# Two-stream, two-layer trunk with RG-LRU, HGRN and S5 mixers plus MLP

A Trainium2 kernel in Tile, and a series of changes to it. Each change is traced through the code, then its result is given.

Two token streams, a with 528 tokens and b with 272, pass through two layers with features on the partitions and tokens along the free dimension. Weights and activations are split into a high and a low part, and `product` adds three matmuls per 128-row block into one PSUM tile, which a vector or scalar instruction evacuates. `mix` runs the RG-LRU, HGRN and S5 steps in the order of `ORDER` and parks their outputs in DRAM; `mix_out` and `mlp` then apply the output projection and the feed-forward block. Each `phase` opens one SBUF pool per tag with a fixed number of slots, stream a on the left side and stream b on the right, so that work of one stream can fill gaps of the other. The order between engines comes from the recorded accesses to each tile, and slots of a tag are taken in code order.

## The inputs

The reference program's inputs, by name, type and shape:

~~~text
x_prompt: float32 [1, 512, 1024]
x_sample: float32 [1, 256, 1024]
meta_tokens: float32 [16, 1024]
norm_mix: float32 [2, 1024]
w_in: float32 [2, 1024, 2944]
conv_w: float32 [2, 4, 384]
conv_b: float32 [2, 384]
rg_wr: float32 [2, 2, 6, 64, 64]
rg_br: float32 [2, 2, 384]
rg_wi: float32 [2, 2, 6, 64, 64]
rg_bi: float32 [2, 2, 384]
rg_lambda: float32 [2, 2, 384]
hgrn_lb_logits: float32 [2, 2, 384]
s5_a_re: float32 [2, 2, 16, 64]
s5_a_im: float32 [2, 2, 16, 64]
s5_log_dt: float32 [2, 2, 16]
s5_b_re: float32 [2, 2, 16, 64, 16]
s5_b_im: float32 [2, 2, 16, 64, 16]
s5_c_re: float32 [2, 2, 16, 16, 64]
s5_c_im: float32 [2, 2, 16, 16, 64]
s5_d: float32 [2, 256]
s5_glu_w: float32 [2, 256, 256]
s5_glu_b: float32 [2, 256]
mix_gain: float32 [2, 1024]
w_out: float32 [2, 1024, 1024]
norm_mlp: float32 [2, 1024]
w_up: float32 [2, 1024, 4096]
w_down: float32 [2, 4096, 1024]
norm_final: float32 [1024]
~~~

## The kernel

This version passes the check below. Parts that the changes do not touch are left out, as marked.

~~~python
import math
from contextlib import ExitStack, contextmanager
import numpy as np
import concourse.bass as bass
import concourse.tile as tile
from concourse import mybir
F32 = mybir.dt.float32
F32R = mybir.dt.float32r
BF16 = mybir.dt.bfloat16
I32 = mybir.dt.int32
AF = mybir.ActivationFunctionType
ALU = mybir.AluOpType
MULT, ADD, SUB = ALU.mult, ALU.add, ALU.subtract
D = 1024
KD = 8
META = 16
L = 2
DFF = 4096
DIN = 2944
EPS = 1e-6
NTB = 66
XA, GA, XQ, XI, XFF, XFB, XG, XU = 0, 384, 768, 1152, 1536, 1920, 2304, 2688
TWO_PI = 2 * math.pi
MAGIC = 12582912.0
# ... lines 25 to 27 left out
GELU_C = 0.044715
ORDER = "hi0 hc0 ri0 rc0 gh0 hf0 hi1 hc1 ri1 rc1 gh1 hf1 hi2 hc2 ri2 rc2 gh2 hf2 si0 sc0 si1 sc1 sf fA fB fC"
def ap(t, off, dims):
    a = t[:] if not isinstance(t, bass.AP) else t
    return bass.AP(a.tensor, a.offset + off, [list(a.ap[0])] + [list(d) for d in dims])
def flat(a):
    names = " ".join("abcdefg"[: len(a.shape) - 1])
    return a.rearrange(f"p {names} -> p ({names})") if len(a.shape) > 2 else a
class Shared:
    def __init__(self, ctx, tc, ins, outs):
        self.tc, self.nc = tc, tc.nc
        self.ins, self.outs = ins, outs
        pool = lambda n, **k: ctx.enter_context(tc.tile_pool(name=n, bufs=1, **k))
        self.cp = pool("c")
        self.dp = pool("dr", space=bass.MemoryType.DRAM)
        self.pp = pool("ps", space=bass.MemoryType.PSUM)
        self.banks = dict(amm=2, bmm=2, hb=2, rb=2)
        self.n = 0
        self.pc = {}
class Stream:
    def __init__(self, ctx, g, name, side, x, y, nx):
        self.g, self.name, self.side = g, name, side
        self.xin, self.yout, self.nx = x, y, nx
        self.T = META + 128 * nx
        self.NC, self.NCH = 2 * nx, self.T // 8
        self.CH = [META + 64 * k for k in range(self.NC)]
        self.halves = tuple((c, min(256 + META * (c == 0), self.T - c), c) for c in range(0, self.T, 256 + META)[: nx // 2]) if nx > 2 else ((0, self.T, 0),)
        self.halves_last = tuple((META + c, 256, c) for c in range(0, self.T - META, 256))
        self.wp = ctx.enter_context(self.tc.tile_pool(name=name + "_w", bufs=1))
        self.op = ctx.enter_context(self.tc.tile_pool(name=name + "_o", bufs=1))
        self.ready = {}
    def __getattr__(self, k):
        return getattr(self.g, k)
    @contextmanager
    def phase(self, name, tags, tmp, bank):
        with ExitStack() as st:
            was = [getattr(self, k, None) for k in ("gp", "tags", "tmp", "bank")]
            self.gp = {t: st.enter_context(self.tc.tile_pool(name=f"{self.name}{name}_{t}", bufs=1, side=self.side, reuse_waits="tile")) for t in tags}
            self.tags, self.tmp, self.bank = tags, tmp, bank
            yield
            self.gp, self.tags, self.tmp, self.bank = was
    def _t(self, pool, shape, dt, tag, bufs):
        self.g.n += 1
        return pool.tile(list(shape), dt, tag=tag, name=f"{tag}_{self.g.n}", bufs=bufs)
    def c(self, shape, tag, dt=F32):
        return self._t(self.cp, shape, dt, tag, 1)
    def t(self, tag, shape=None, dt=F32):
        tag = tag or self.tmp
        shape = shape or (128, self.T)
        assert math.prod(shape[1:]) <= self.tags[tag][0], (tag, shape)
        return self._t(self.gp[tag], shape, dt, tag, self.tags[tag][1])
    def s(self, shape=None, dt=F32):
        return self.t(None, shape, dt)
    @contextmanager
    def using(self, tmp, bank):
        was = self.tmp, self.bank
        self.tmp, self.bank = tmp, bank
        yield
        self.tmp, self.bank = was
    def ps(self, tag=None):
        tag = tag or self.bank
        if tag == "mm":
            tag = self.name + tag
        return self._t(self.pp, (128, 512), F32, tag, self.banks[tag])
    def dram(self, shape, tag):
        return self._t(self.dp, shape, F32, tag, 1)
    def buffers(self):
        self.pbd = self.c((128, self.NC, 2, 64), self.name + "pbd")
        self.nc.gpsimd.memset(flat(self.pbd[:]), 0.0)
        self.hdr = [self.dram((128, self.T), f"{self.name}h{k}") for k in range(KD)]
        self.ydr = [self.dram((128, self.T), f"{self.name}y{k}") for k in range(KD)]
    def setup(self):
        nc, g = self.nc, self.g
        ident = g.ident = self.c((128, 128), "ident")
        nc.vector.memset(ident[:], 1.0)
        nc.gpsimd.affine_select(out=ident[:], in_=ident[:], pattern=[[-1, 128]], compare_op=ALU.is_equal, fill=0.0, base=0, channel_multiplier=1)
        g.ones = self.c((128, 1), "ones")
        nc.vector.memset(self.ones[:], 1.0)
        g.bones = self.c((128, 128), "bones")
        nc.vector.memset(self.bones[:], 0.0)
        for h in range(2):
            nc.vector.memset(self.bones[h * 64 : h * 64 + 64, h * 64 : h * 64 + 64], 1.0)
        g.zb = self.c((1, 2), "zb", BF16)
        nc.vector.memset(self.zb[:], 0.0)
        g.consts = {}
        for n, v in (("eps", EPS), ("eps4", 4 * EPS), ("eps16", 16 * EPS), ("halfpi", math.pi / 2)):
            self.consts[n] = t = self.c((128, 1), "k_" + n)
            nc.vector.memset(t[:], v)
        a, b = self.s((128, 64), I32), self.s((128, 64), I32)
        nc.gpsimd.iota(a[:], pattern=[[0, 64]], base=0, channel_multiplier=1)
        nc.gpsimd.iota(b[:], pattern=[[1, 64]], base=0, channel_multiplier=0)
        nc.vector.tensor_scalar(out=a[:], in0=a[:], scalar1=63, scalar2=None, op0=ALU.bitwise_and)
        nc.vector.tensor_tensor(out=a[:], in0=a[:], in1=b[:], op=ALU.bitwise_xor)
        g.masks = {}
        for m in (1, 2, 4, 8, 16, 32):
            mk = self.c((128, 64), f"mk{m}", I32)
            nc.vector.tensor_scalar(out=b[:], in0=a[:], scalar1=2 * m - 0.5, scalar2=None, op0=ALU.is_lt)
            nc.vector.tensor_scalar(out=mk[:], in0=a[:], scalar1=m - 0.5, scalar2=None, op0=ALU.is_gt)
            nc.vector.tensor_tensor(out=mk[:], in0=mk[:], in1=b[:], op=MULT)
            self.masks[m] = mk
        g.eye2 = self.c((32, 16), "eye2")
        nc.vector.tensor_tensor(out=self.eye2[:], in0=ident[0:32, 0:16], in1=ident[0:32, 16:32], op=ADD)
        g.sdr = [
            dict(E=self.dram((4, 2, 128, 2, 2, 128), f"E{l}"), F=self.dram((4, 2, 128, 2, 2, 128), f"F{l}"), W=self.dram((8, 32, 240), f"W{l}"), TB=self.dram((8, 128, 2, 2, NTB), f"TB{l}"), r8=self.c((128, 16), f"r8{l}"))
            for l in range(L)
        ]
    def params(self):
        nc, g, ident = self.nc, self.g, self.ident
        I = self.ins
# ... lines 137 to 144 left out
        r = self.s((16, 32))
        nc.sync.dma_start(r[:], I["s5_d"].rearrange("l (gp x) -> (l gp) x", x=32))
        ps = self.ps()
        nc.tensor.transpose(ps[0:32, 0:16], r[:], ident[0:16, 0:16])
# ... lines 149 to 153 left out
        for g2 in range(2):
            nc.sync.dma_start(ld[g2 : g2 + 1, :], I["s5_log_dt"].rearrange("l d (gp g2) -> g2 (l d gp)", g2=2)[g2 : g2 + 1])
        ps = self.ps()
        nc.tensor.matmul(ps[:, 0:32], sel[:], ld[:], start=True, stop=True)
# ... lines 158 to 196 left out
        for n in ("rg_br", "rg_bi", "s5_glu_b"):
            a = self.pc[n]
            self.half[n] = t = self.c((128, a.shape[1]), "h_" + n)
            nc.vector.tensor_scalar(out=t[:], in0=a, scalar1=0.5, scalar2=None, op0=MULT)
    def gate_weights(self, l, i):
        gw = self.t("gw", (128, 2, 2, 128))
        self.nc.gpsimd.memset(flat(gw[:]), 0.0)
        for g, n in ((0, "rg_wr"), (1, "rg_wi")):
            for par in range(2):
                r = slice(par * 64, par * 64 + 64)
                self.nc.sync.dma_start(gw[r, :, g, r], self.ins[n][l, :, 2 * i + par].rearrange("d k j -> k d j"))
        return gw
    def columns(self, n, group, q=None):
        nc = self.nc
# ... lines 211 to 213 left out
        for name, pat in group:
            a = self.ins[name]
            a = a.rearrange("l d (gp g2) p -> (l d gp) (g2 p)", g2=2) if pat is None else a.rearrange(pat, p=128)
            (q or nc.sync).dma_start(r[off : off + a.shape[0], :], a)
            where[name] = (off, a.shape[0])
            off += a.shape[0]
        ps = self.ps()
        nc.tensor.transpose(ps[:, 0:off], r[0:off, :], self.ident[0:off, 0:off])
        col = self.c((128, off), f"pc{n}")
        nc.scalar.activation(col[:], ps[:, 0:off], AF.Copy)
        for name, (o, w) in where.items():
            self.pc[name] = col[:, o : o + w]
    def load(self, first):
        nc, T = self.nc, self.T
        src = [(self.ins["meta_tokens"], META)]
        src += [(self.xin[0, i * 128 : i * 128 + 128], 128) for i in range(self.nx)]
        xs = []
        for a, n in src:
            xs.append((self.t("x", (n, D)), n))
            nc.sync.dma_start(xs[-1][0][:], a)
            if len(xs) == 3:
                self.fetch("w_in", 0, XFF)
        if first:
            first.columns(2, [("norm_mix", "l (k p) -> (l k) p")], nc.scalar)
        gain = self.pc["norm_mix"]
        h = [self.t("h") for _ in range(KD)]
        self.x = [(self._t(self.op, (128, T), F32R, f"xh{k}", 1), self._t(self.op, (128, T), F32R, f"xl{k}", 1)) for k in range(KD)]
        stat = [self.ps("hb") for _ in self.halves]
        sq = self.c((128, 8), self.name + "sq")
        for b, (c0, w, _) in enumerate(self.halves):
            sl = slice(c0, c0 + w)
            parts = ((0, 1, 2), (3, 4))[b]
            o = 0
            for i in parts:
                x, n = xs[i]
                junk = self.t("m", (n, D))
                nc.scalar.activation(junk[:], x[:], AF.Square, accum_out=sq[0:n, i : i + 1])
                nc.tensor.matmul(stat[b][:, o : o + n], ap(sq[0:n], i, [[0, 128]]), self.ident[0:n, 0:n], start=True, stop=True)
                o += n
            for k in range(KD):
                ps = self.ps("mm")
                o = 0
                for i in parts:
                    x, n = xs[i]
                    nc.tensor.transpose(ps[:, o : o + n], x[:, k * 128 : k * 128 + 128], self.ident[0:n, 0:n])
                    o += n
                gk = gain[:, k : k + 1]
                hi, lo = self.x[k]
                nc.scalar.activation(hi[:, sl], ps[:, 0:w], AF.Copy, scale=gk)
                nc.vector.scalar_tensor_tensor(out=lo[:, sl], in0=ps[:, 0:w], scalar=gk, in1=hi[:, sl].bitcast(F32), op0=MULT, op1=SUB)
                (nc.vector.tensor_copy, nc.scalar.copy)[k % 2](h[k][:, sl], ps[:, 0:w])
        if first:
            first.params()
        self.r1 = self._t(self.op, (128, T), F32, "r1", 1)
        self.rstd([(x[:, 0:w], c0, w) for x, (c0, w, _) in zip(stat, self.halves)], 1.0 / D, "eps", out=self.r1)
        for k in range(KD):
            nc.sync.dma_start(self.hdr[k][:], h[k][:])
    def final(self, m, t):
# ... lines 272 to 277 left out
        self.done.append(t)
        was, self.sq = self.sq, self.s((128, n))
        nc.scalar.activation(self.sq[:], t[:], AF.Square)
        if 0 < m < KD - 1:
            nc.gpsimd.tensor_tensor(out=self.sq[:], in0=self.sq[:], in1=was[:], op=ADD)
        def turn(i, b):
            ps = self.ps("hb")
            for k in range(4):
                nc.tensor.transpose(ps[:, k * 128 : k * 128 + 128], self.done[4 * b + k][:, i * 128 : i * 128 + 128], self.ident[:])
            return ps
        def put(i, b, o):
            (nc.sync, nc.scalar)[b].dma_start(self.yout[0, i * 128 : i * 128 + 128, b * 512 : b * 512 + 512], o[:])
# ... lines 290 to 294 left out
        if m == KD - 1:
            ps = self.ps("rb")
            for i in range(nt):
                for j, q in enumerate((was, self.sq)):
                    nc.tensor.matmul(ps[:, i : i + 1], q[:, i * 128 : i * 128 + 128], self.ones[:, 0:1], start=(j == 0), stop=(j == 1))
            st = self.t("t", (128, nt))
# ... lines 301 to 303 left out
            for i in range(nt):
# ... lines 305 to 310 left out
                put(i, 1, o)
    def split(self, k, y, gain, rs=None, n=None):
        nc, n = self.nc, n or self.T
        hi = self._t(self.op, (128, n), F32R, f"xh{k}", 1)
        lo = self._t(self.op, (128, n), F32R, f"xl{k}", 1)
        if rs is None:
            nc.scalar.activation(hi[:], y[:], AF.Copy, scale=gain)
            nc.vector.scalar_tensor_tensor(out=lo[:], in0=y[:], scalar=gain, in1=hi[:].bitcast(F32), op0=MULT, op1=SUB)
        else:
            nc.vector.scalar_tensor_tensor(out=y[:], in0=y[:], scalar=gain, in1=rs[:], op0=MULT, op1=MULT)
            nc.scalar.activation(hi[:], y[:], AF.Copy)
            nc.gpsimd.tensor_tensor(out=lo[:], in0=y[:], in1=hi[:].bitcast(F32), op=SUB)
        return hi, lo
    def sumsq(self, ys):
        nc = self.nc
        acc = None
        for y in ys:
            q = self.s()
            nc.scalar.activation(q[:], y[:], AF.Square)
            if acc is not None:
                nc.gpsimd.tensor_tensor(out=q[:], in0=q[:], in1=acc[:], op=ADD)
            acc = q
        return self.total(acc, self.halves)
    def total(self, acc, parts, w=None):
        out = []
        for c0, n, _ in parts:
            ps = self.ps()
            self.nc.tensor.matmul(ps[:, 0:n], ap(self.ones, 0, [[0, 128]]) if w is None else w[:], acc[:, c0 : c0 + n], start=True, stop=True)
            out.append((ps[:, 0:n], c0, n))
        return out
    def rstd(self, pss, scale, eps, out=None):
        r = out or self.s()
        for ps, c0, n in pss:
            self.nc.scalar.activation(r[:, c0 : c0 + n], ps, AF.Ln, scale=scale, bias=self.consts[eps][:])
        self.nc.scalar.activation(r[:], r[:], AF.Exp, scale=-0.5)
        return r
    def wsplit(self, raw):
        hi = self._t(self.wp, raw.shape, F32R, "wh", 2)
        lo = self._t(self.wp, raw.shape, F32R, "wl", 2)
        self.nc.scalar.activation(hi[:], raw, AF.Copy)
        self.nc.gpsimd.tensor_tensor(out=lo[:], in0=raw, in1=hi[:].bitcast(F32), op=SUB)
        return hi, lo
    def raw(self, shape):
        return self._t(self.wp, shape, F32, "wr", 2)
    def product(self, w, xs, halves, evac):
        nc = self.nc
        for b, (c0, n, o) in enumerate(halves):
            ps = self.ps("mm")
            last = len(xs) - 1
            for k, (xh, xl) in enumerate(xs):
                wh, wl = w[k]
                nc.tensor.matmul(ps[:, 0:n], wh, xh[:, c0 : c0 + n], start=(k == 0), stop=False)
                nc.tensor.matmul(ps[:, 0:n], wh, xl[:, c0 : c0 + n], start=False, stop=False)
                nc.tensor.matmul(ps[:, 0:n], wl, xh[:, c0 : c0 + n], start=False, stop=(k == last))
            evac(b, ps[:, 0:n])
    def fetch(self, name, l, c):
        key = name, l, c
        if key not in self.ready:
            raw = self.raw((128, KD, 128))
            self.nc.sync.dma_start(raw[:], self.ins[name][l].rearrange("(k p) f -> p k f", p=128)[:, :, c : c + 128])
            hi, lo = self.wsplit(raw[:])
            self.ready[key] = [(hi[:, k], lo[:, k]) for k in range(KD)]
        return self.ready[key]
    def project(self, l, cols, evacs):
        for c, ev in zip(cols, evacs):
            self.product(self.fetch("w_in", l, c), self.x, self.halves, ev)
    def scaled(self, out):
        def ev(b, ps):
            c0, n, _ = self.halves[b]
            sl = slice(c0, c0 + n)
            self.nc.vector.tensor_tensor(out=out[:, sl], in0=ps, in1=self.r1[:, sl], op=MULT)
        return ev
    def gelu(self, x):
        nc = self.nc
        u = self.s()
        nc.scalar.activation(u[:], x[:], AF.Square)
        nc.vector.scalar_tensor_tensor(out=u[:], in0=u[:], scalar=1.0 / GELU_C, in1=x[:], op0=ADD, op1=MULT)
        nc.scalar.activation(u[:], u[:], AF.Tanh, scale=math.sqrt(2.0 / math.pi) * GELU_C)
        nc.vector.scalar_tensor_tensor(out=x[:], in0=u[:], scalar=1.0, in1=x[:], op0=ADD, op1=MULT)
    def rglru_in(self, l, i):
        nc, T = self.nc, self.T
        xp = self.s((128, T + 3))
        for c0, n in ((0, 2), (T + 2, 1)):
            nc.gpsimd.memset(xp[:, c0 : c0 + n], 0.0)
        gw = self.gate_weights(l, i)
        def ev(b, ps):
            c0, n, _ = self.halves[b]
            nc.vector.tensor_tensor(out=xp[:, c0 + 2 : c0 + 2 + n], in0=ps, in1=self.r1[:, c0 : c0 + n], op=MULT)
        g = self.s()
        self.project(l, (XA + 128 * i, GA + 128 * i), (ev, self.scaled(g)))
        return xp, g, gw
    def rglru(self, l, i, xp, g, gw):
        nc, W = self.nc, self.T
        cw = lambda j: self.pc["conv_w"][:, (l * 4 + j) * 3 + i : (l * 4 + j) * 3 + i + 1]
        xc = self.s()
        nc.scalar.activation(xc[:], xp[:, 0:W], AF.Identity, scale=cw(0), bias=self.pc["conv_b"][:, l * 3 + i : l * 3 + i + 1])
# ... lines 407 to 409 left out
        for d in range(2):
            c = (l * 2 + d) * 3 + i
            col = lambda t: t[:, c : c + 1]
            t = [self.s((128, W)) for _ in range(2)]
            for gi, b in ((0, "rg_br"), (1, "rg_bi")):
                for c0, n, _ in self.halves:
                    ps = self.ps()
                    nc.tensor.matmul(ps[:, 0:n], gw[:, d, gi], xc[:, c0 : c0 + n], start=True, stop=True)
                    nc.scalar.activation(t[gi][:, c0 : c0 + n], ps[:, 0:n], AF.Tanh, scale=0.5, bias=col(self.half[b]))
            a, q = self.s((128, W)), self.s((128, W))
# ... lines 420 to 426 left out
        self.gelu(g)
        hs = []
        for d in range(2):
            (a, q), t = aq[d], ts[d]
            with self.tc.issue_after(before.ins):
                nc.scalar.activation(q[:], q[:], AF.Sqrt)
            nc.vector.tensor_tensor(out=q[:], in0=q[:], in1=t[1][:], op=MULT)
# ... lines 434 to 436 left out
            else:
                rev = lambda x: ap(x, W - 1, [[-1, W]])
                nc.vector.tensor_tensor_scan(out=rev(hh), data0=rev(a), data1=rev(q), initial=0.0, op0=MULT, op1=ADD)
            hs.append(hh)
        nc.gpsimd.tensor_tensor(out=hs[0][:], in0=hs[0][:], in1=hs[1][:], op=ADD)
        nc.vector.tensor_tensor(out=g[:], in0=g[:], in1=hs[0][:], op=MULT)
# ... lines 443 to 458 left out
    def to_tokens(self, src, dst, dstm):
        nc, w = self.nc, 128 * self.nx
        ps = self.ps()
        for k in range(self.nx):
            nc.tensor.transpose(ps[:, k * 128 : k * 128 + 128], src[:, META + 128 * k : META + 128 * k + 128], self.ident[:])
        pm, o = (ps, w) if w < 512 else (None, 0)
        if dstm is not None:
            pm = pm or self.ps()
            nc.tensor.transpose(pm[0:META, o : o + 128], src[:, 0:META], self.ident[:])
        nc.scalar.activation(flat(dst[:]), ps[:, 0:w], AF.Copy)
        if dstm is not None:
            nc.scalar.activation(dstm[:], pm[0:META, o : o + 128], AF.Copy)
# ... lines 471 to 488 left out
    def hgrn(self, l, FP, K2, Q, V):
# ... lines 490 to 492 left out
        K = self.s()
# ... lines 494 to 496 left out
        QF = self.t("hd", (128, 2, T))
# ... lines 498 to 515 left out
        SB = self.t("hd", (128, 2, n, 64))
# ... lines 517 to 543 left out
        O = self.s()
# ... lines 545 to 572 left out
    def hgrn_gate(self, l, i):
        nc = self.nc
        g, t = self.s(), self.s()
        self.project(l, [XG + 128 * i], [self.scaled(g)])
        nc.scalar.activation(t[:], g[:], AF.Tanh, scale=0.5)
        nc.vector.scalar_tensor_tensor(out=g[:], in0=t[:], scalar=1.0, in1=g[:], op0=ADD, op1=MULT)
        return g
    def s5_setup(self, l):
# ... lines 581 to 585 left out
        BRI = self.s((128, 2, 16, 16))
# ... lines 587 to 590 left out
        def sm(w):
            if pools[1] + w > 576:
                pools[:] = [self.s((128, 576)), 0]
            pools[1] += w
            return pools[0][:, pools[1] - w : pools[1]]
        def cmul(o, a, b, t, tt=tt):
            tt(out=t[0], in0=a[1], in1=b[1], op=MULT)
            tt(out=t[1], in0=a[0], in1=b[1], op=MULT)
            tt(out=o[1], in0=a[1], in1=b[0], op=MULT)
            tt(out=o[0], in0=a[0], in1=b[0], op=MULT)
            tt(out=o[0], in0=o[0], in1=t[0], op=SUB)
            tt(out=o[1], in0=o[1], in1=t[1], op=ADD)
# ... lines 603 to 618 left out
        PW = self.s((128, 2, 16, 9))
# ... lines 620 to 677 left out
        CL = self.s((128, 4, 2, 64))
# ... lines 679 to 684 left out
        BD = [self.s((128, 2, 8, 32)) for _ in range(2)]
# ... lines 686 to 691 left out
        CT = self.s((128, 4, 128))
# ... lines 693 to 696 left out
        for qd in range(4):
            pt = self.ps()
            for d in range(2):
                g0 = 8 * d + 2 * qd
                pwr = lambda ri, n0, st, n: ap(PW, ri * 144 + g0 * 9 + n0, [[9, 2], [st, n], [0, 16]])
                EN, tE = self.s((128, 2, 2, 8, 16)), self.s((128, 2, 2, 8, 16))
                p = [pwr(i, 7 * d, 1 - 2 * d, 8) for i in range(2)]
# ... lines 704 to 713 left out
                ET = self.s((128, 2, 2, 128))
# ... lines 715 to 730 left out
    def s5_in(self, l, ft):
        x = self.s()
        self.project(l, [XU + 128 * ft], [self.scaled(x)])
        return x
    def s5(self, l, ft, XUt):
        nc, dr, N = self.nc, self.sdr[l], self.NCH
        tt = nc.vector.tensor_tensor
        ng = min(4, self.tags[self.tmp][0] // 128)
        X = [self.s((N, ng, 8, 16)) for _ in range(8 // ng)]
        for b in range(2):
# ... lines 741 to 745 left out
        ZT = [self.s((N, ng, 8, 16)) for _ in range(8 // ng)]
        for gq in range(4):
            gp = ft * 4 + gq
            UT, TB = self.s((128, 256)), self.s((128, 2, 2, NTB))
            TT = UT[:].rearrange("p (g f) -> p g f", g=2)
            U = self.t("su", (128, 2, N))
            if ng == 4:
                E, F = (self.s((128, 2, 2, 128)) for _ in range(2))
                e, f = ([x[:, d] for d in range(2)] for x in (E, F))
                nc.sync.dma_start(flat(E[:]).rearrange("p (d x) -> p d x", d=2), dr["E"][gp // 2, :, :, gp % 2].rearrange("d p r f -> p d (r f)"))
            else:
                e, f = ([self.s((128, 2, 128)) for _ in range(2)] for _ in range(2))
                for d in range(2):
                    nc.sync.dma_start(flat(e[d][:]), dr["E"][gp // 2, d, :, gp % 2].rearrange("p r f -> p (r f)"))
            ps = self.ps()
            for g2 in range(2):
                g = gq * 2 + g2
                nc.tensor.transpose(ps[:, g2 * N : g2 * N + N], flat(X[g // ng][:, g % ng]), self.ident[0:N, 0:N])
            nc.scalar.activation(flat(U[:]), ps[:, 0 : 2 * N], AF.Copy)
            nc.sync.dma_start(flat(TB[:]), flat(dr["TB"][gp]))
            if ng == 4:
                nc.sync.dma_start(flat(F[:]).rearrange("p (d x) -> p d x", d=2), dr["F"][gp // 2, :, :, gp % 2].rearrange("d p r f -> p d (r f)"))
            else:
                for d in range(2):
                    nc.sync.dma_start(flat(f[d][:]), dr["F"][gp // 2, d, :, gp % 2].rearrange("p r f -> p (r f)"))
            w = dr["W"][gp]
            for g2 in range(2):
                nc.sync.dma_start(TT[:, g2], bass.AP(w.tensor, w.offset + g2 * 16 * 240, [[16, 8], [240, 16], [1, 128]]))
            AB = self.s((128, 2, 2, 2, N))
            AB = AB[:, 0], AB[:, 1]
            ps = self.ps()
            for d in range(2):
                for ri in range(2):
                    for g2 in range(2):
                        nc.tensor.matmul(ps[g2 * 64 : g2 * 64 + 64, (d * 2 + ri) * N : (d * 2 + ri) * N + N], e[d][:, ri, g2 * 64 : g2 * 64 + 64], U[:, g2], start=True, stop=True)
            o = lambda t, o, s1: ap(t, o, [[2 * N, 2], [s1, 2], [1, N]])
            tb = lambda i: ap(TB, i * 2 * NTB, [[NTB, 2], [0, 2], [1, N]])
            tt(out=o(AB[0], 0, N), in0=o(ps, 0, N), in1=tb(0), op=MULT)
            tt(out=o(AB[1], 0, N), in0=o(ps, N, -N), in1=tb(1), op=MULT)
            v = lambda t, o: ap(t, o, [[2 * N, 2], [1, N]])
            nc.gpsimd.tensor_tensor(out=v(AB[0], 0), in0=v(AB[0], 0), in1=v(AB[1], 0), op=ADD)
            nc.gpsimd.tensor_tensor(out=v(AB[0], N), in0=v(AB[0], N), in1=v(AB[1], N), op=SUB)
            GH = self.s((128, 2, 2, 2, N))
            GH = GH[:, 0], GH[:, 1]
            for d in range(2):
                for ri in range(2):
                    x = (d * 2 + ri) * N
                    sc = lambda t: ap(t, x, [[1, N]]) if d == 0 else ap(t, x + N - 1, [[-1, N]])
                    nc.vector.tensor_tensor_scan(out=sc(GH[0]), data0=ap(dr["r8"], 8 * d + gp, [[0, N]]), data1=sc(AB[0]), initial=0.0, op0=MULT, op1=ADD)
            tt(out=o(AB[0], 0, N), in0=o(GH[0], 0, N), in1=tb(0), op=MULT)
            tt(out=o(AB[1], 0, N), in0=o(GH[0], N, -N), in1=tb(1), op=MULT)
            for d in range(2):
                for ri, op in ((0, SUB), (1, ADD)):
                    x = (d * 2 + ri) * N
                    sh = lambda t: ap(t, x + d, [[1, N - 1]])
                    nc.gpsimd.tensor_tensor(out=ap(GH[1], x + 1 - d, [[1, N - 1]]), in0=sh(AB[0]), in1=sh(AB[1]), op=op)
                nc.gpsimd.memset(ap(GH[1], d * 2 * N + (0, N - 1)[d], [[N, 2]]), 0.0)
            for g2 in range(2):
                ps = self.ps()
# ... lines 805 to 807 left out
                for d in range(2):
                    for ri in range(2):
                        nc.tensor.matmul(out, GH[1][r, d, ri], f[d][r, ri], start=False, stop=(d == 1 and ri == 1))
                for b, zt in enumerate(ZT):
                    nc.scalar.activation(zt[:, :, gq * 2 + g2], ps[0:N, b * ng * 16 : b * ng * 16 + ng * 16].rearrange("p (j h) -> p j h", j=ng), AF.Copy)
# ... lines 813 to 821 left out
    def s5_glu(self, l, Z):
        nc = self.nc
        gw = [self.s((128, 256)) for _ in range(2)]
        for k in range(2):
            nc.sync.dma_start(gw[k][:], self.ins["s5_glu_w"][l, k * 128 : k * 128 + 128])
        ys = []
        for m in range(2):
            t = self.s()
            for c0, n, _ in self.halves:
                ps = self.ps()
                for k in range(2):
                    nc.tensor.matmul(ps[:, 0:n], gw[k][:, m * 128 : m * 128 + 128], Z[k][:, c0 : c0 + n], start=(k == 0), stop=(k == 1))
                nc.scalar.activation(t[:, c0 : c0 + n], ps[:, 0:n], AF.Tanh, scale=0.25, bias=self.half["s5_glu_b"][:, l * 2 + m : l * 2 + m + 1])
            ys.append(t)
        for t, z in zip(ys, Z):
            nc.vector.scalar_tensor_tensor(out=t[:], in0=t[:], scalar=1.0, in1=z[:], op0=ADD, op1=MULT)
        return ys
    def norm_in(self, l, h):
        gain = self.pc["norm_mix"]
        self.x = [self.split(k, h[k], gain[:, l * KD + k : l * KD + k + 1]) for k in range(KD)]
        self.fetch("w_in", l, XFF)
        pss = self.sumsq(h)
        self.r1 = self._t(self.op, (128, self.T), F32, "r1", 1)
        self.rstd(pss, 1.0 / D, "eps", out=self.r1)
        for k in range(KD):
            self.nc.sync.dma_start(self.hdr[k][:], h[k][:])
    def mix(self, l, tables=None):
        nc = self.nc
        got = {}
        def finish(k0, nk):
            ys = []
            for k in range(k0, k0 + nk):
                ys.append(self.s())
                nc.sync.dma_start(ys[-1][:], self.ydr[k][:])
            r = self.rstd(self.sumsq(ys), 1.0 / (128 * nk), "eps4" if k0 == 3 else "eps16")
            for k, y in enumerate(ys, k0):
                self.x[k] = self.split(k, y, self.pc["mix_gain"][:, l * KD + k : l * KD + k + 1], r)
        keep = lambda k, y: nc.sync.dma_start(self.ydr[k][:], y[:])
        def step(op, i):
            if op == "hi":
                got["h", i] = self.hgrn_in(l, i)
            elif op == "hc":
                got["o", i] = self.hgrn(l, *got["h", i])
            elif op == "gh":
                got["g", i] = self.hgrn_gate(l, i)
            elif op == "hf":
                o = got["o", i]
                nc.vector.tensor_tensor(out=o[:], in0=o[:], in1=got["g", i][:], op=MULT)
                keep(3 + i, o)
            elif op == "ri":
                got["r", i] = self.rglru_in(l, i)
            elif op == "rc":
                keep(i, self.rglru(l, i, *got["r", i]))
            elif op == "si":
                got["s", i] = self.s5_in(l, i)
            elif op == "sc":
                got["z", i] = self.s5(l, i, got["s", i])
            elif op == "sf":
                for j, y in enumerate(self.s5_glu(l, [got["z", 0], got["z", 1]])):
                    keep(6 + j, y)
        for w in ORDER.split():
            if w == "si0" and tables:
                tables()
            tag = "hs" if w[0] == "h" or w in ("gh0", "gh1", "gh2", "fB") else "ss" if w[0] == "s" and "ss" in self.tags else "rs"
            with self.using(tag, "hb" if tag == "hs" else "rb"):
                if w[0] == "f":
                    finish(*dict(fA=(0, 3), fB=(3, 3), fC=(6, 2))[w])
                else:
                    step(w[:2], int(w[2:] or 0))
    def mix_out(self, l):
        nc = self.nc
        n, halves = (self.T, self.halves) if l < L - 1 else (128 * self.nx, self.halves_last)
        new = []
        src = self.ins["w_out"][l].rearrange("(k p) f -> p k f", p=128)
        for m in range(KD):
            raw = self.raw((128, KD, 128))
            nc.sync.dma_start(raw[:], src[:, :, m * 128 : m * 128 + 128])
            hi, lo = self.wsplit(raw[:])
            t, res = self.t("h", (128, n)), self.s((128, n))
            nc.sync.dma_start(res[:], self.hdr[m][:, self.T - n : self.T])
            def ev(b, ps, t=t, res=res):
                c0, w, o = halves[b]
                nc.vector.tensor_tensor(out=t[:, o : o + w], in0=ps, in1=res[:, o : o + w], op=ADD)
            self.product([(hi[:, k], lo[:, k]) for k in range(KD)], self.x, halves, ev)
            new.append(t)
        return new
    def mlp(self, l, h):
        nc = self.nc
        n = h[0].shape[1]
        halves = self.halves if n == self.T else tuple((o, w, o) for _, w, o in self.halves_last)
        self.x = [self.split(k, h[k], self.pc["norm_mlp"][:, l * KD + k : l * KD + k + 1], n=n) for k in range(KD)]
        self.fetch("w_up", l, 0)
        down = self.ins["w_down"][l]
        NB = 8
# ... lines 916 to 922 left out
                    def ev(bb, ps, t=t):
                        sl = slice(halves[bb][0], halves[bb][0] + halves[bb][1])
                        nc.scalar.activation(t[:, sl], ps, AF.Relu)
                        nc.vector.tensor_tensor(out=t[:, sl], in0=t[:, sl], in1=ps, op=MULT)
# ... lines 927 to 932 left out
        def downs(b, us):
            for mq in range(2):
                for mp in range(2):
                    raw = self.raw((128, 4, 256))
                    c0 = mq * 512 + mp * 256
                    nc.sync.dma_start(raw[:], down[b * 512 : b * 512 + 512, c0 : c0 + 256].rearrange("(k p) f -> p k f", p=128))
                    hi, lo = self.wsplit(raw[:])
                    for mi in range(2):
                        m = mq * 4 + mp * 2 + mi
                        ms_ = slice(mi * 128, mi * 128 + 128)
                        def ev(bb, ps, t=h[m]):
                            sl = slice(halves[bb][0], halves[bb][0] + halves[bb][1])
                            nc.vector.tensor_tensor(out=t[:, sl], in0=ps, in1=t[:, sl], op=ADD)
                        self.product([(hi[:, k, ms_], lo[:, k, ms_]) for k in range(4)], us, halves, ev)
                        if b == NB - 1:
                            nc.vector.tensor_tensor(out=h[m][:], in0=h[m][:], in1=r2[:], op=MULT)
                            if l == L - 1:
                                self.final(m, h[m])
# ... lines 951 to 957 left out
        pss = self.total(acc, halves)
        ms, r2 = self.s((128, n)), self._t(self.op, (128, n), F32, "r1", 1)
        for ps, c0, w in pss:
            nc.vector.tensor_scalar(out=ms[:, c0 : c0 + w], in0=ps, scalar1=1.0 / D, scalar2=EPS, op0=MULT, op1=ADD)
        for t in h:
            nc.vector.tensor_tensor(out=t[:], in0=t[:], in1=ms[:], op=MULT)
        nc.vector.reciprocal(r2[:], ms[:])
        for b in range(NB):
            nxt = ups(b + 1) if b + 1 < NB else None
            downs(b, us)
            us = nxt
        return h
    def mixers(self, l, tables=None, **k):
        U = self.T + 3
        with self.phase(f"m{l}", {t: (dict(gw=512, hm=128, hn=32, su=2 * self.NCH, hd=2 * self.T).get(t, U), n) for t, n in k.items()}, "rs", "rb"):
            self.mix(l, tables)
    def feed(self, l, **k):
        with self.phase(f"f{l}", {t: (dict(u=2 * self.T, t=512).get(t, self.T), n) for t, n in k.items()}, "m", "mm"):
            h = self.mlp(l, self.mix_out(l))
            if l + 1 < L:
                self.norm_in(l + 1, h)
MIX_A = dict(gw=2, hm=3, hn=4, su=2, hd=5, hs=8, rs=13)
MIX_B = dict(gw=2, hm=3, hn=4, su=2, hd=5, hs=9, rs=15)
def trunk_kernel(tc, ins, outs):
    with ExitStack() as ctx:
        g = Shared(ctx, tc, ins, outs)
        a = Stream(ctx, g, "a", "left", ins["x_prompt"], outs[0], 4)
        b = Stream(ctx, g, "b", "right", ins["x_sample"], outs[1], 2)
        with a.phase("s0", dict(t=(576, 11)), "t", "rb"):
            a.setup()
            a.buffers()
            b.buffers()
            with b.phase("i", dict(x=(D, 3), m=(D, 2), h=(b.T, 8)), "m", "mm"):
                b.load(a)
            with a.phase("i", dict(x=(D, 5), m=(D, 1), h=(a.T, 8)), "m", "mm"):
                a.load(None)
            b.mixers(0, lambda: a.s5_setup(0), **MIX_B)
        a.mixers(0, **MIX_A)
        b.feed(0, h=8, m=2, u=6)
        with b.phase("s1", dict(t=(576, 11)), "t", "rb"):
            b.s5_setup(1)
        b.mixers(1, **MIX_B)
        a.feed(0, h=8, m=3, u=6)
        a.mixers(1, **MIX_A)
        b.feed(1, h=8, m=2, u=6, t=6)
        a.feed(1, h=8, m=3, u=8, t=9)
_INS = [
    "x_prompt", "x_sample", "meta_tokens", "norm_mix", "w_in", "conv_w", "conv_b", "rg_wr", "rg_br", "rg_wi", "rg_bi", "rg_lambda",
    "hgrn_lb_logits", "s5_a_re", "s5_a_im", "s5_log_dt", "s5_b_re", "s5_b_im", "s5_c_re", "s5_c_im", "s5_d", "s5_glu_w", "s5_glu_b",
    "mix_gain", "w_out", "norm_mlp", "w_up", "w_down", "norm_final",
]
_OUTS = [((1, 512, 1024), "float32"), ((1, 256, 1024), "float32")]
def kernel(**inputs):
    import concourse.bacc as _bacc
    import concourse.tile as _tile
    from concourse import mybir as _mybir
    from concourse.bass_utils import run_bass_kernel_spmd as _run
    nc = _bacc.Bacc("TRN2", target_bir_lowering=False, num_devices=1)
    arrays, ins, outs = {}, {}, []
    for name in _INS:
        a = np.ascontiguousarray(inputs[name])
        arrays[f"in_{name}_dram"] = a
        ins[name] = nc.dram_tensor(f"in_{name}_dram", a.shape, _mybir.dt.from_np(a.dtype), kind="ExternalInput").ap()
    for i, (shape, dtype) in enumerate(_OUTS):
        outs.append(nc.dram_tensor(f"out_{i}_dram", shape, _mybir.dt.from_np(np.dtype(dtype)), kind="ExternalOutput").ap())
    with _tile.TileContext(nc, schedule_with_timeline_sim=True) as tc:
        trunk_kernel(tc, ins, outs)
    r = _run(nc, [arrays], core_ids=[0])
    return tuple(r.results[0][f"out_{i}_dram"] for i in range(len(_OUTS)))
~~~

## The check

Each version is built for the chip and then run in the instruction-level simulator with its race detector on. The run must end, and the outputs must be finite and agree with the reference within bounds. A version can fail by a data race (a PSUM bank conflict among them), a semaphore race, a deadlock, NaN or inf, wrong values, a read of memory that it has not written, or a refusal by the build. The simulator fills memory that was never written with NaN and refuses most reads of bytes that still belong to an earlier tile. Tile gives a tile its slot at its first write; tiles of one tag take their slots in the order in which the code first writes them, while other ready work may be reordered; a deadlock over slots is found when the kernel is built.

## Change 1, to the kernel above

This one passes the check and is taken as given; a later change starts from it.

~~~diff
--- before.py
+++ after.py
@@ -86,8 +86,6 @@
         self.tmp, self.bank = was
     def ps(self, tag=None):
         tag = tag or self.bank
-        if tag == "mm":
-            tag = self.name + tag
         return self._t(self.pp, (128, 512), F32, tag, self.banks[tag])
     def dram(self, shape, tag):
         return self._t(self.dp, shape, F32, tag, 1)
@@ -251,7 +249,7 @@
                 nc.tensor.matmul(stat[b][:, o : o + n], ap(sq[0:n], i, [[0, 128]]), self.ident[0:n, 0:n], start=True, stop=True)
                 o += n
             for k in range(KD):
-                ps = self.ps("mm")
+                ps = self.ps(self.name + "mm")
                 o = 0
                 for i in parts:
                     x, n = xs[i]
@@ -355,7 +353,7 @@
     def product(self, w, xs, halves, evac):
         nc = self.nc
         for b, (c0, n, o) in enumerate(halves):
-            ps = self.ps("mm")
+            ps = self.ps(self.name + "mm")
             last = len(xs) - 1
             for k, (xh, xl) in enumerate(xs):
                 wh, wl = w[k]
@@ -972,7 +970,7 @@
         with self.phase(f"m{l}", {t: (dict(gw=512, hm=128, hn=32, su=2 * self.NCH, hd=2 * self.T).get(t, U), n) for t, n in k.items()}, "rs", "rb"):
             self.mix(l, tables)
     def feed(self, l, **k):
-        with self.phase(f"f{l}", {t: (dict(u=2 * self.T, t=512).get(t, self.T), n) for t, n in k.items()}, "m", "mm"):
+        with self.phase(f"f{l}", {t: (dict(u=2 * self.T, t=512).get(t, self.T), n) for t, n in k.items()}, "m", "rb"):
             h = self.mlp(l, self.mix_out(l))
             if l + 1 < L:
                 self.norm_in(l + 1, h)
@@ -987,9 +985,9 @@
             a.setup()
             a.buffers()
             b.buffers()
-            with b.phase("i", dict(x=(D, 3), m=(D, 2), h=(b.T, 8)), "m", "mm"):
+            with b.phase("i", dict(x=(D, 3), m=(D, 2), h=(b.T, 8)), "m", "rb"):
                 b.load(a)
-            with a.phase("i", dict(x=(D, 5), m=(D, 1), h=(a.T, 8)), "m", "mm"):
+            with a.phase("i", dict(x=(D, 5), m=(D, 1), h=(a.T, 8)), "m", "rb"):
                 a.load(None)
             b.mixers(0, lambda: a.s5_setup(0), **MIX_B)
         a.mixers(0, **MIX_A)
~~~

## Change 2, on top of change 1

This one passes the check and is taken as given; later changes start from it.

~~~diff
--- before.py
+++ after.py
@@ -41,7 +41,7 @@
         self.cp = pool("c")
         self.dp = pool("dr", space=bass.MemoryType.DRAM)
         self.pp = pool("ps", space=bass.MemoryType.PSUM)
-        self.banks = dict(amm=2, bmm=2, hb=2, rb=2)
+        self.banks = dict(mm=3, hb=3, rb=2)
         self.n = 0
         self.pc = {}
 class Stream:
@@ -61,11 +61,9 @@
     @contextmanager
     def phase(self, name, tags, tmp, bank):
         with ExitStack() as st:
-            was = [getattr(self, k, None) for k in ("gp", "tags", "tmp", "bank")]
             self.gp = {t: st.enter_context(self.tc.tile_pool(name=f"{self.name}{name}_{t}", bufs=1, side=self.side, reuse_waits="tile")) for t in tags}
             self.tags, self.tmp, self.bank = tags, tmp, bank
             yield
-            self.gp, self.tags, self.tmp, self.bank = was
     def _t(self, pool, shape, dt, tag, bufs):
         self.g.n += 1
         return pool.tile(list(shape), dt, tag=tag, name=f"{tag}_{self.g.n}", bufs=bufs)
@@ -249,7 +247,7 @@
                 nc.tensor.matmul(stat[b][:, o : o + n], ap(sq[0:n], i, [[0, 128]]), self.ident[0:n, 0:n], start=True, stop=True)
                 o += n
             for k in range(KD):
-                ps = self.ps(self.name + "mm")
+                ps = self.ps("mm")
                 o = 0
                 for i in parts:
                     x, n = xs[i]
@@ -349,11 +347,11 @@
         self.nc.gpsimd.tensor_tensor(out=lo[:], in0=raw, in1=hi[:].bitcast(F32), op=SUB)
         return hi, lo
     def raw(self, shape):
-        return self._t(self.wp, shape, F32, "wr", 2)
+        return self._t(self.wp, shape, F32, "wr", 3)
     def product(self, w, xs, halves, evac):
         nc = self.nc
         for b, (c0, n, o) in enumerate(halves):
-            ps = self.ps(self.name + "mm")
+            ps = self.ps("mm")
             last = len(xs) - 1
             for k, (xh, xl) in enumerate(xs):
                 wh, wl = w[k]
@@ -783,8 +781,7 @@
             v = lambda t, o: ap(t, o, [[2 * N, 2], [1, N]])
             nc.gpsimd.tensor_tensor(out=v(AB[0], 0), in0=v(AB[0], 0), in1=v(AB[1], 0), op=ADD)
             nc.gpsimd.tensor_tensor(out=v(AB[0], N), in0=v(AB[0], N), in1=v(AB[1], N), op=SUB)
-            GH = self.s((128, 2, 2, 2, N))
-            GH = GH[:, 0], GH[:, 1]
+            GH = [self.s((128, 2, 2, N)) for _ in range(2)]
             for d in range(2):
                 for ri in range(2):
                     x = (d * 2 + ri) * N
@@ -843,7 +840,7 @@
         self.rstd(pss, 1.0 / D, "eps", out=self.r1)
         for k in range(KD):
             self.nc.sync.dma_start(self.hdr[k][:], h[k][:])
-    def mix(self, l, tables=None):
+    def mix(self, l):
         nc = self.nc
         got = {}
         def finish(k0, nk):
@@ -878,8 +875,6 @@
                 for j, y in enumerate(self.s5_glu(l, [got["z", 0], got["z", 1]])):
                     keep(6 + j, y)
         for w in ORDER.split():
-            if w == "si0" and tables:
-                tables()
             tag = "hs" if w[0] == "h" or w in ("gh0", "gh1", "gh2", "fB") else "ss" if w[0] == "s" and "ss" in self.tags else "rs"
             with self.using(tag, "hb" if tag == "hs" else "rb"):
                 if w[0] == "f":
@@ -965,40 +960,41 @@
             downs(b, us)
             us = nxt
         return h
-    def mixers(self, l, tables=None, **k):
+    def mixers(self, l, **k):
         U = self.T + 3
         with self.phase(f"m{l}", {t: (dict(gw=512, hm=128, hn=32, su=2 * self.NCH, hd=2 * self.T).get(t, U), n) for t, n in k.items()}, "rs", "rb"):
-            self.mix(l, tables)
+            self.mix(l)
     def feed(self, l, **k):
         with self.phase(f"f{l}", {t: (dict(u=2 * self.T, t=512).get(t, self.T), n) for t, n in k.items()}, "m", "rb"):
             h = self.mlp(l, self.mix_out(l))
             if l + 1 < L:
                 self.norm_in(l + 1, h)
-MIX_A = dict(gw=2, hm=3, hn=4, su=2, hd=5, hs=8, rs=13)
-MIX_B = dict(gw=2, hm=3, hn=4, su=2, hd=5, hs=9, rs=15)
+MIX_A = dict(gw=2, hm=3, hn=4, su=2, hd=5, hs=9, rs=13)
+MIX_B = dict(gw=2, hm=3, hn=4, su=2, hd=5, hs=9, rs=12, ss=18)
 def trunk_kernel(tc, ins, outs):
     with ExitStack() as ctx:
         g = Shared(ctx, tc, ins, outs)
         a = Stream(ctx, g, "a", "left", ins["x_prompt"], outs[0], 4)
         b = Stream(ctx, g, "b", "right", ins["x_sample"], outs[1], 2)
-        with a.phase("s0", dict(t=(576, 11)), "t", "rb"):
+        with a.phase("s0", dict(p=(10752, 1), t=(576, 11)), "t", "rb"):
             a.setup()
             a.buffers()
             b.buffers()
             with b.phase("i", dict(x=(D, 3), m=(D, 2), h=(b.T, 8)), "m", "rb"):
                 b.load(a)
-            with a.phase("i", dict(x=(D, 5), m=(D, 1), h=(a.T, 8)), "m", "rb"):
-                a.load(None)
-            b.mixers(0, lambda: a.s5_setup(0), **MIX_B)
+            a.s5_setup(0)
+        b.mixers(0, **MIX_B)
+        with a.phase("i", dict(x=(D, 5), m=(D, 1), h=(a.T, 8)), "m", "rb"):
+            a.load(None)
         a.mixers(0, **MIX_A)
-        b.feed(0, h=8, m=2, u=6)
-        with b.phase("s1", dict(t=(576, 11)), "t", "rb"):
-            b.s5_setup(1)
+        b.feed(0, h=8, m=3, u=6)
+        with a.phase("s1", dict(p=(10752, 1), t=(576, 11)), "t", "rb"):
+            a.s5_setup(1)
         b.mixers(1, **MIX_B)
         a.feed(0, h=8, m=3, u=6)
         a.mixers(1, **MIX_A)
-        b.feed(1, h=8, m=2, u=6, t=6)
-        a.feed(1, h=8, m=3, u=8, t=9)
+        b.feed(1, h=8, m=3, u=6, t=6)
+        a.feed(1, h=8, m=3, u=6, t=9)
 _INS = [
     "x_prompt", "x_sample", "meta_tokens", "norm_mix", "w_in", "conv_w", "conv_b", "rg_wr", "rg_br", "rg_wi", "rg_bi", "rg_lambda",
     "hgrn_lb_logits", "s5_a_re", "s5_a_im", "s5_log_dt", "s5_b_re", "s5_b_im", "s5_c_re", "s5_c_im", "s5_d", "s5_glu_w", "s5_glu_b",
~~~

## Change 3, on top of change 2

~~~diff
--- before.py
+++ after.py
@@ -39,6 +39,7 @@
         self.ins, self.outs = ins, outs
         pool = lambda n, **k: ctx.enter_context(tc.tile_pool(name=n, bufs=1, **k))
         self.cp = pool("c")
+        self.wp = pool("w")
         self.dp = pool("dr", space=bass.MemoryType.DRAM)
         self.pp = pool("ps", space=bass.MemoryType.PSUM)
         self.banks = dict(mm=3, hb=3, rb=2)
@@ -53,7 +54,6 @@
         self.CH = [META + 64 * k for k in range(self.NC)]
         self.halves = tuple((c, min(256 + META * (c == 0), self.T - c), c) for c in range(0, self.T, 256 + META)[: nx // 2]) if nx > 2 else ((0, self.T, 0),)
         self.halves_last = tuple((META + c, 256, c) for c in range(0, self.T - META, 256))
-        self.wp = ctx.enter_context(self.tc.tile_pool(name=name + "_w", bufs=1))
         self.op = ctx.enter_context(self.tc.tile_pool(name=name + "_o", bufs=1))
         self.ready = {}
     def __getattr__(self, k):
@@ -341,13 +341,13 @@
         self.nc.scalar.activation(r[:], r[:], AF.Exp, scale=-0.5)
         return r
     def wsplit(self, raw):
-        hi = self._t(self.wp, raw.shape, F32R, "wh", 2)
-        lo = self._t(self.wp, raw.shape, F32R, "wl", 2)
+        hi = self._t(self.wp, raw.shape, F32R, "wh", 3)
+        lo = self._t(self.wp, raw.shape, F32R, "wl", 3)
         self.nc.scalar.activation(hi[:], raw, AF.Copy)
         self.nc.gpsimd.tensor_tensor(out=lo[:], in0=raw, in1=hi[:].bitcast(F32), op=SUB)
         return hi, lo
     def raw(self, shape):
-        return self._t(self.wp, shape, F32, "wr", 3)
+        return self._t(self.wp, shape, F32, "wr", 4)
     def product(self, w, xs, halves, evac):
         nc = self.nc
         for b, (c0, n, o) in enumerate(halves):
@@ -970,7 +970,7 @@
             if l + 1 < L:
                 self.norm_in(l + 1, h)
 MIX_A = dict(gw=2, hm=3, hn=4, su=2, hd=5, hs=9, rs=13)
-MIX_B = dict(gw=2, hm=3, hn=4, su=2, hd=5, hs=9, rs=12, ss=18)
+MIX_B = dict(gw=2, hm=3, hn=4, su=2, hd=5, hs=9, rs=15)
 def trunk_kernel(tc, ins, outs):
     with ExitStack() as ctx:
         g = Shared(ctx, tc, ins, outs)
~~~

The change gives both streams one weight pool with three "wh", three "wl" and four "wr" slots, and replaces `rs=12, ss=18` in `MIX_B` by `rs=15`. Two things are to be checked: whether 15 "rs" slots cover the tiles live at once in stream b's `s5`, with `GH` as two tiles, and whether each prefetch in `ready` is consumed before the shared slots run out.

`MIX_B` no longer has an "ss" key, so `mix` runs `si0` to `sf` under "rs", 275 wide, and `ng` is 275 // 128 = 2. There are four `X` and four `ZT`, and trip `gq` reads only `X[gq]`. In trip 1, `X[2]`, `X[3]`, four `ZT`, `UT`, `TB`, two `f`, one `AB` and two `GH` are at most 13 live tiles; the first `GH` has its last shown read before the second is written. Both `e` tiles had their last read in the matmuls before `AB`. `got["z", 0]` makes 14 in `sc1`, and `XUt` kept to the end would make 15. Trip 0 has three `X` but no `ZT` yet, and trips 2 and 3 have fewer `X`. The 15 slots cover every trip.

A prefetch under `("w_in", l, XFF)` is written by a stream's `load` or `norm_in` and used in its `mixers(l)`. `trunk_kernel` puts `a.load(None)` after `b.mixers(0, **MIX_B)`, and `a.feed(0, ...)` after `b.mixers(1, **MIX_B)`. One prefetch and one tile pair in a product therefore hold two of three "wh" and "wl" slots, and "wr" tiles end inside `wsplit`.

Verdict: it passes the check.

Result: the version passed the check.

## Change 4, on top of change 2

~~~diff
--- before.py
+++ after.py
@@ -39,6 +39,7 @@
         self.ins, self.outs = ins, outs
         pool = lambda n, **k: ctx.enter_context(tc.tile_pool(name=n, bufs=1, **k))
         self.cp = pool("c")
+        self.wp = pool("w")
         self.dp = pool("dr", space=bass.MemoryType.DRAM)
         self.pp = pool("ps", space=bass.MemoryType.PSUM)
         self.banks = dict(mm=3, hb=3, rb=2)
@@ -53,7 +54,6 @@
         self.CH = [META + 64 * k for k in range(self.NC)]
         self.halves = tuple((c, min(256 + META * (c == 0), self.T - c), c) for c in range(0, self.T, 256 + META)[: nx // 2]) if nx > 2 else ((0, self.T, 0),)
         self.halves_last = tuple((META + c, 256, c) for c in range(0, self.T - META, 256))
-        self.wp = ctx.enter_context(self.tc.tile_pool(name=name + "_w", bufs=1))
         self.op = ctx.enter_context(self.tc.tile_pool(name=name + "_o", bufs=1))
         self.ready = {}
     def __getattr__(self, k):
@@ -341,13 +341,13 @@
         self.nc.scalar.activation(r[:], r[:], AF.Exp, scale=-0.5)
         return r
     def wsplit(self, raw):
-        hi = self._t(self.wp, raw.shape, F32R, "wh", 2)
-        lo = self._t(self.wp, raw.shape, F32R, "wl", 2)
+        hi = self._t(self.wp, raw.shape, F32R, "wh", 3)
+        lo = self._t(self.wp, raw.shape, F32R, "wl", 3)
         self.nc.scalar.activation(hi[:], raw, AF.Copy)
         self.nc.gpsimd.tensor_tensor(out=lo[:], in0=raw, in1=hi[:].bitcast(F32), op=SUB)
         return hi, lo
     def raw(self, shape):
-        return self._t(self.wp, shape, F32, "wr", 3)
+        return self._t(self.wp, shape, F32, "wr", 4)
     def product(self, w, xs, halves, evac):
         nc = self.nc
         for b, (c0, n, o) in enumerate(halves):
@@ -781,7 +781,8 @@
             v = lambda t, o: ap(t, o, [[2 * N, 2], [1, N]])
             nc.gpsimd.tensor_tensor(out=v(AB[0], 0), in0=v(AB[0], 0), in1=v(AB[1], 0), op=ADD)
             nc.gpsimd.tensor_tensor(out=v(AB[0], N), in0=v(AB[0], N), in1=v(AB[1], N), op=SUB)
-            GH = [self.s((128, 2, 2, N)) for _ in range(2)]
+            GH = self.s((128, 2, 2, 2, N))
+            GH = GH[:, 0], GH[:, 1]
             for d in range(2):
                 for ri in range(2):
                     x = (d * 2 + ri) * N
~~~

The change replaces the per-stream weight pools by one in `Shared`, with three "wh", three "wl" and four "wr" slots, and makes `GH` two views of one tile. Two things are to be checked: whether the views of `GH` fit the tag's width and address disjoint halves, and whether prefetched weights held in `ready` leave enough shared slots for the stream that runs next.

`GH` has shape `(128, 2, 2, 2, N)`, 8N columns: 528 for stream a with N = 66, and 272 for stream b with N = 34. The tag widths are T + 3, 531 and 275, so the assertion in `t` holds. `GH[:, 0]` starts at 0 and `GH[:, 1]` at 4N, and `ap` adds `a.offset`. The largest offset used in either view is 2N + N + N - 1 = 4N - 1, so the halves are disjoint. In `GH[1]` the shifted writes leave columns 0 and N for `d` 0 and 3N - 1 and 4N - 1 for `d` 1; the `memset` fills exactly these, so the matmuls read only written data.

`ready` receives `("w_in", l, XFF)` from `load` and `norm_in`. Stream b's layer 0 entry is used in `b.mixers(0, **MIX_B)`, written before `a.load(None)`; its layer 1 entry is used in `b.mixers(1, **MIX_B)`, written before `a.feed(0, ...)`. Stream a's entries go straight to the `a.mixers` call that follows them. One prefetch and one pair in a product take two of three "wh" and "wl" slots, leaving one free.

Verdict: it passes the check.

Result: the version passed the check.

## Change 5, on top of change 2

~~~diff
--- before.py
+++ after.py
@@ -39,6 +39,7 @@
         self.ins, self.outs = ins, outs
         pool = lambda n, **k: ctx.enter_context(tc.tile_pool(name=n, bufs=1, **k))
         self.cp = pool("c")
+        self.wp = pool("w")
         self.dp = pool("dr", space=bass.MemoryType.DRAM)
         self.pp = pool("ps", space=bass.MemoryType.PSUM)
         self.banks = dict(mm=3, hb=3, rb=2)
@@ -53,7 +54,6 @@
         self.CH = [META + 64 * k for k in range(self.NC)]
         self.halves = tuple((c, min(256 + META * (c == 0), self.T - c), c) for c in range(0, self.T, 256 + META)[: nx // 2]) if nx > 2 else ((0, self.T, 0),)
         self.halves_last = tuple((META + c, 256, c) for c in range(0, self.T - META, 256))
-        self.wp = ctx.enter_context(self.tc.tile_pool(name=name + "_w", bufs=1))
         self.op = ctx.enter_context(self.tc.tile_pool(name=name + "_o", bufs=1))
         self.ready = {}
     def __getattr__(self, k):
@@ -341,13 +341,13 @@
         self.nc.scalar.activation(r[:], r[:], AF.Exp, scale=-0.5)
         return r
     def wsplit(self, raw):
-        hi = self._t(self.wp, raw.shape, F32R, "wh", 2)
-        lo = self._t(self.wp, raw.shape, F32R, "wl", 2)
+        hi = self._t(self.wp, raw.shape, F32R, "wh", 3)
+        lo = self._t(self.wp, raw.shape, F32R, "wl", 3)
         self.nc.scalar.activation(hi[:], raw, AF.Copy)
         self.nc.gpsimd.tensor_tensor(out=lo[:], in0=raw, in1=hi[:].bitcast(F32), op=SUB)
         return hi, lo
     def raw(self, shape):
-        return self._t(self.wp, shape, F32, "wr", 3)
+        return self._t(self.wp, shape, F32, "wr", 4)
     def product(self, w, xs, halves, evac):
         nc = self.nc
         for b, (c0, n, o) in enumerate(halves):
@@ -767,8 +767,7 @@
             w = dr["W"][gp]
             for g2 in range(2):
                 nc.sync.dma_start(TT[:, g2], bass.AP(w.tensor, w.offset + g2 * 16 * 240, [[16, 8], [240, 16], [1, 128]]))
-            AB = self.s((128, 2, 2, 2, N))
-            AB = AB[:, 0], AB[:, 1]
+            AB = [self.s((128, 2, 2, N)) for _ in range(2)]
             ps = self.ps()
             for d in range(2):
                 for ri in range(2):
@@ -781,7 +780,8 @@
             v = lambda t, o: ap(t, o, [[2 * N, 2], [1, N]])
             nc.gpsimd.tensor_tensor(out=v(AB[0], 0), in0=v(AB[0], 0), in1=v(AB[1], 0), op=ADD)
             nc.gpsimd.tensor_tensor(out=v(AB[0], N), in0=v(AB[0], N), in1=v(AB[1], N), op=SUB)
-            GH = [self.s((128, 2, 2, N)) for _ in range(2)]
+            GH = self.s((128, 2, 2, 2, N))
+            GH = GH[:, 0], GH[:, 1]
             for d in range(2):
                 for ri in range(2):
                     x = (d * 2 + ri) * N
@@ -970,7 +970,7 @@
             if l + 1 < L:
                 self.norm_in(l + 1, h)
 MIX_A = dict(gw=2, hm=3, hn=4, su=2, hd=5, hs=9, rs=13)
-MIX_B = dict(gw=2, hm=3, hn=4, su=2, hd=5, hs=9, rs=12, ss=18)
+MIX_B = dict(gw=2, hm=3, hn=4, su=2, hd=5, hs=9, rs=12, ss=12)
 def trunk_kernel(tc, ins, outs):
     with ExitStack() as ctx:
         g = Shared(ctx, tc, ins, outs)
~~~

The change shares one deeper weight pool between the streams, makes `AB` two tiles and `GH` one, and lowers "ss" in `MIX_B` from 18 slots to 12. Two things are to be checked: whether prefetches in `ready` are consumed before the other stream needs their slots, and whether 12 "ss" slots cover the `X`, `ZT`, `f`, `AB`, `GH` and other tiles live together in stream b's `s5`.

`b.load(a)` prefetches `("w_in", 0, XFF)` and `b.mixers(0, **MIX_B)` uses it before `a.load(None)`; `norm_in`'s entry is used in the same stream's `mixers(1)` before the other stream's next `feed`. One prefetch and one pair in use take two of three "wh" slots, so no circle starts here.

Stream b's `ng` is 275 // 128 = 2. In `sc1`, trip `gq` 1, the line `tt(out=o(AB[1], 0, N), ...)` reading `ps` makes the first write of `AB[1]`. The 12 "ss" slots are held by `got["z", 0]`, `X[2]`, `X[3]`, four `ZT`, `UT`, `TB`, two `f` and `AB[0]`.

`AB[0]` waits for the gpsimd add that reads `AB[1]`; `TB` and `f` wait for `GH`, made from that sum. `UT` serves, through `TT`, the two `g2` groups that the `start=False` matmuls continue. The two "rb" banks hold `ps`, which the blocked line must read, and the first group, which needs `GH[1]`. The second group has no bank, so `UT` stays, and the transposes of `X[2]` and `X[3]` queue behind it. `ZT` and `got["z", 0]` end later still. Every holder waits for `AB[1]`.

Verdict: it deadlocks.

Result: the version deadlocked.

~~~text
DeadlockException: Deadlock detected!
Tile m_1324_7137 (needed by I-7138, InstDMACopy from kernel.py::894) is waiting for a slot of tag 'm' of pool 'bf0_m' (bufs=3); all of that tag's slots are held by m_1306_7032, m_1312_7067, m_1318_7102.
Tile gw_1088_5980 (needed by I-5981, InstMemset from kernel.py::199) is waiting for a slot of tag 'gw' of pool 'am0_gw' (bufs=2); all of that tag's slots are held by gw_856_4280, gw_972_5130.
Tile ss_642_3162 (needed by I-3173, InstTensorTensor from kernel.py::779) is waiting for a slot of tag 'ss' of pool 'bm0_ss' (bufs=12); all of that tag's slots are held by ss_600_3000, ss_611_3053, ss_612_3054, ss_615_3073, ss_616_3074, ss_617_3075, ss_618_3076, ss_633_3143, ss_634_3144, ss_638_3148, ss_639_3149, ss_641_3161.
[cut]
~~~
